# A change to a kernel

A Trainium2 kernel in raw Bass. Each change is traced through the code before it is run; then its result is given, and at the end why.

## The inputs

From the reference program:

~~~python
D_MODEL = 1024
BATCH = 1
SEQ = 512
DEPTH = 1
CTX_LEN = 256
GRID_W = 64
NA_HEADS = 8
HEAD_DIM = 64
NA_WIDTH = NA_HEADS * HEAD_DIM
NA_WIN_ROWS = 8
NA_WIN_COLS = 16
GM_GROUPS = 8
GM_CHUNK = 128
GM_WIDTH = D_MODEL // 2
GM_GROUP_DIM = GM_WIDTH // GM_GROUPS
PEER_HEADS = 8
PEER_N_KEYS = 128
PEER_EXPERTS = PEER_N_KEYS * PEER_N_KEYS
PEER_TOPK = 16
PEER_QDIM = 256
PEER_HALF = PEER_QDIM // 2
PEER_BLOCK = 128
ADA_CHUNKS = 6
EPS = 1e-6
NEG_INF = -1e30
IN_SPLITS = (NA_WIDTH, 2 * NA_WIDTH, 3 * NA_WIDTH, 3 * NA_WIDTH + GM_WIDTH,
             3 * NA_WIDTH + 2 * GM_WIDTH, 3 * NA_WIDTH + 2 * GM_WIDTH + D_MODEL)
IN_COLS = 3 * NA_WIDTH + 2 * GM_WIDTH + 2 * D_MODEL
ATT_HEADS = 8
ATT_KV_HEADS = 2
ATT_HEAD_DIM = 64
ATT_GROUP = ATT_HEADS // ATT_KV_HEADS
WINDOW = 128
ATT_BLOCK = 128
RET_HEADS = 4
RET_KEY_DIM = 128
RET_VAL_DIM = 256
RET_CHUNK = 128
D_FF = -(-8 * D_MODEL // (3 * 256)) * 256
ATT_Q_W = ATT_HEADS * ATT_HEAD_DIM
D_IN = sum(IN_WIDTHS)
def setup_inputs(seed=0):
    out = dict(first_inputs(seed))
    for name, value in second_inputs(seed + 1).items():
        if name != "x":
            out[name + "_2"] = value
    return out
def setup_inputs(seed=0):
    import zlib
    import numpy as np
    out = dict(_drawn_inputs(seed))
    spreads = {}
    factors = {'ctx': 4.958,
     'c_ctx': 3.24,
     'ada_b': 2.836,
     'norm1_g': 8.0,
     'norm2_g': 41.071,
     'na_rpb': 36.061,
     'gm_ln_g': 23.683,
     'gm_bs': 8.0,
     'final_g': 4.511,
     'norm_mix_2': 3.615,
     'att_sinks_2': 64.0,
     'ret_gn_gain_2': 8.0,
     'norm_ffn_2': 12.054,
     'final_norm_2': 8.012}
    for name, (base, spread) in spreads.items():
        noise = np.random.default_rng([zlib.crc32(name.encode()), seed]).standard_normal(out[name].shape)
        drawn = base * np.exp(spread * noise) if base else spread * noise
        out[name] = __import__('jax').numpy.asarray(drawn.astype(out[name].dtype))
    for name, factor in factors.items():
        out[name] = (out[name] * factor).astype(out[name].dtype)
    return out
~~~

## The kernel

This version passes the check below. Parts that the changes do not touch are left out, as marked.

~~~python
import math
from contextlib import ExitStack
import concourse.bass as bass
from concourse import mybir
F32 = mybir.dt.float32
FR = mybir.dt.float32r
U32 = mybir.dt.uint32
BF = mybir.dt.bfloat16
U16 = mybir.dt.uint16
ALU = mybir.AluOpType
ACT = mybir.ActivationFunctionType
AX_X = mybir.AxisListType.X
P = 128
D = 1024
KB = D // P
S = 512
TB = S // P
CTX = 256
R = 4
# ... lines 20 to 22 left out
NH = 8
SCALE = HD ** -0.5
# ... lines 25 to 29 left out
G0 = {}
NT = 0
for _name, _n in PARTS:
    G0[_name] = NT
# ... lines 34 to 36 left out
COLS = {}
# ... lines 38 to 43 left out
TD = TB - 1
FT = 16
FS = P // FT
SD = TD * P - FT
STEPS = SD // 4
ORDER = (TD, TD - 1, *range(TD - 1))
LEAD_IT = 9
GATE_IT = LEAD_IT + 1
# ... lines 52 to 66 stand in the diff
CONST0 = 48
MASKED = -3e38
class Tally:
# ... lines 70 to 76 left out
    def enter(self, reg, per):
        self.reg, self.per, self.first = reg, per, self.n
    def leave(self, times):
        assert self.n - self.first == self.per, (self.n - self.first, self.per)
        self.n, self.reg = self.first + self.per * times, None
# ... lines 82 to 86 left out
def build(nc, A, out):
    with ExitStack() as ctx:
        def sem(name):
            return ctx.enter_context(nc.semaphore(name))
        def allocator(stack):
            def tile(name, shape, dt=F32):
                big = 4 * math.prod(shape[1:]) >= 2048
                return stack.enter_context(nc.sbuf_tensor(name, shape, dt, align_bytes=1024 if big else 32))
            return tile
# ... lines 96 to 99 left out
        gsc = sb("gsc", [P, 3, KB])
        ident = sb("ident", [P, P])
        ones = sb("ones", [P, P])
        iota = sb("iota", [P, P])
        eps = sb("eps", [P, 1])
        eps2 = sb("eps2", [P, 1])
        fcol = sb("fcol", [P, 2, KB])
        rc = sb("rc", [P, TB])
# ... lines 108 to 111 left out
        rms, rstd = rr[:, 0, :], rr[:, 1, :]
        sc_row = rr[:, :, :].rearrange("p a b -> p (a b)")
        wraw = sb("wraw", [P, R, KB, P])
        whi = sb("whi", [P, R, KB, P], FR)
        wlo = sb("wlo", [P, R, KB, P], FR)
        X = sb("X", [P, KB, S])
        HH = sb("HH", [P, KB, S], FR)
        HL = sb("HL", [P, KB, S], FR)
        T = sb("T", [P, KB, S])
        m1 = ExitStack()
        a1 = allocator(m1)
        s2 = ExitStack()
        ada1 = allocator(s2)("ada1", [P, 16, D])
        s2.close()
        s2 = ExitStack()
# ... lines 127 to 133 left out
        s2 = ExitStack()
# ... lines 135 to 160 left out
        s2 = ExitStack()
        a2 = allocator(s2)
        SG = a2("SG", [P, 16, S])
# ... lines 164 to 169 left out
        GV = T[:, 4:8, :]
# ... lines 171 to 173 left out
        a1 = allocator(m1)
# ... lines 175 to 184 left out
        few_gates = a1("few_gates", [P, FT])
        few_wexp = a1("few_wexp", [P, FT])
        few_pick = a1("few_pick", [P, FT])
        s2 = ExitStack()
        a2 = allocator(s2)
        last = a2("last", [P, 2, NH, 16])
# ... lines 191 to 196 left out
        s2.close()
        s2 = ExitStack()
        a2 = allocator(s2)
        OI = a2("OI", [P, 8, P], FR)
# ... lines 201 to 207 stand in the diff
        SC = GS[:, 1, :, :].rearrange("p a b -> p (a b)").rearrange("p (b n k) -> p b n k", b=TB, n=16)
        keysT = T[:, 0:4, :].rearrange("p a b -> p (a b)").rearrange("p (n k) -> p n k", k=P)
        cand = T[:, 0:4, :].rearrange("p a b -> p (a b)").rearrange("p (h a b) -> p h a b", h=NH, a=16)
        small = T[:, 4:6, :].rearrange("p a b -> p (a b)").rearrange("p (t n a) -> p t n a", t=TB, n=16)
        tki = T[:, 6:8, :].rearrange("p a b -> p (a b)").bitcast(U32).rearrange("p (t n a) -> p t n a", t=TB, n=16)
        OJ = T[:, 0:4, :].rearrange("p q (t j) -> p q t j", j=P)
# ... lines 214 to 226 stand in the diff
        YFEW = T[:, 0:2, :].rearrange("p a b -> p (a b)")
        UROW = X[:, :, :].rearrange("p a b -> p (a b)").rearrange("p (n c) -> p n c", c=D)
        m1 = ExitStack()
        a1 = allocator(m1)
        ATH = a1("ATH", [P, 4, S], FR)
        ATL = a1("ATL", [P, 4, S], FR)
        OT = a1("OT", [P, 8, S])
        s2 = ExitStack()
        a2 = allocator(s2)
# ... lines 236 to 238 left out
        RV = a2("RV", [P, 4, D])
# ... lines 240 to 251 left out
        AE = flat[:, 0:1024].rearrange("p (b h k) -> p b h k", b=2, h=2)
# ... lines 253 to 256 left out
        s2 = ExitStack()
# ... lines 258 to 269 left out
        a1 = allocator(hid)
# ... lines 271 to 273 left out
        low_banks = ctx.enter_context(nc.psum_tensor("bank", [P, 4, S], F32))
        bank = [low_banks[:, b, :] for b in range(4)]
        x_row = low_banks[:, 2:4, :].rearrange("p b s -> p (b s)")
        pair = [ctx.enter_context(nc.psum_tensor(f"pair{b}", [P, 2, S], F32)) for b in range(2)]
# ... lines 278 to 284 left out
        act_dram = nc.dram_tensor("act_dram", (P, P, SD), F32).ap()
# ... lines 286 to 292 left out
        dot_act = sem("dot_act")
        row_added = sem("row_added")
        w_known = sem("w_known")
        w_hi = sem("w_hi")
        w_lo = sem("w_lo")
        tile_done = sem("tile_done")
        tile_evac = sem("tile_evac")
        ring_in = [sem(f"ring_in{s}") for s in range(R)]
        ada1_in = [sem(f"ada1_in{a}" + ("_or_gates" if a < 2 else "_or_few" if a < 6 else "")) for a in range(8)]
        gates_in = ada1_in[0:2]
        few_out, few_in, few_gate_out, few_gate_in = ada1_in[2:6]
        ada_used = sem("ada_used")
# ... lines 305 to 312 stand in the diff
        const2_in = sem("const2_in")
        n_eps = sem("n_eps")
        r_pv = sem("r_pv")
# ... lines 316 to 330 left out
        st_sum = sem("st_sum")
        st_root = sem("st_root")
# ... lines 333 to 399 left out
        g_out = [sem(f"g_out{b}") for b in range(2)]
        act_out = [sem(f"act_out{b}") for b in range(2)]
        pw = sem("pw")
        pw_hi = sem("pw_hi")
# ... lines 404 to 432 left out
        def bc(ap, axis, n):
            dims = [list(x) for x in ap.ap]
            dims.insert(axis, [0, n])
            return bass.AP(tensor=ap.tensor, offset=ap.offset, ap=dims)
# ... lines 437 to 455 left out
        def kept(j):
            return kept0[:, j - KEPT, :] if j < KEPT_GATES else kept1[:, j - KEPT_GATES, :]
# ... lines 458 to 461 left out
        def _(sp):
# ... lines 463 to 468 left out
            sp.dma_start(X[:, 0:4, :], A["x"][:, 0:4, :]).then_inc(x_in, 16)
# ... lines 470 to 482 left out
            def load_ada(a, slot):
# ... lines 484 to 487 left out
                sp.dma_start(adaw[:, slot, :], A["ada"][a - 16, :, :]).then_inc(ring_in[slot], 16)
# ... lines 489 to 515 left out
            sp.wait_ge(tile_evac, G0["wq"])
            sp.dma_start(x_dram[:, :, :], X[:, :, :]).then_inc(x_moved, 16)
# ... lines 518 to 526 left out
            def few_gates_over():
                sp.wait_ge(tk_gate, 1)
                sp.dma_start(few_gate_dram[:, :], gsel[few_tokens, TD - 1, :]).then_inc(few_gate_out, 16)
                sp.wait_ge(few_gate_out, 48)
                sp.dma_start(few_gates[:, :], few_gate_dram.rearrange("t (s f) -> (t s) f", f=FT)).then_inc(few_gate_in, 16)
            def store_g(b, part):
                sp.wait_ge(g_evac, min(b * 32 + 32, 2 * STEPS))
                sp.dma_start(gate_dram[8 * part:8 * part + 8, :, b, :].rearrange("g i c -> i g c"),
                             GS[:, b % 2, 32 * part:32 * part + 32, :].rearrange("p (g u) t -> p g (u t)", u=4))\
                    .then_inc(g_out[b % 2], 16)
            stored_at = [min(-(-16 * (b + 1) * GATE_TILES // STEPS), GATE_TILES) + 6 for b in range(2 * TD)]
            for n in range(GATE_TILES + TAIL):
# ... lines 539 to 541 left out
                for b in range(2 * TD):
                    if 0 <= n - stored_at[b] < 4:
                        store_g(b, n - stored_at[b])
# ... lines 545 to 551 stand in the diff
                sp.wait_ge(g_out[b], 64 * TD)
            for u in range(R):
                sp.wait_ge(act_out[u % 2], 16 * (u // 2 + 1))
# ... lines 555 to 560 left out
            for b in range(2):
                sp.wait_ge(act_out[b], 16 * KEPT // 2)
            def load_v(i, half, gates=True, stored=True):
                for u in range(R):
                    load_w(i * 4 + (G0["V"] + 4 + u), u)
                    if stored:
                        load_ag(i * 4 + (4 + u), u)
                if gates:
                    sp.wait_ge(pw_lo, i * 4 + 4)
                    load_gates(i + 2, half)
# ... lines 571 to 580 stand in the diff
                for u in range(4):
                    load_w(i * 4 + (G0["aq"] + u), u)
            sp.wait_ge(tile_evac, evac_before(G0["down"]))
            sp.dma_start(sc_row, bass.AP(tensor=A["fin"].tensor, offset=0, ap=[[0, P], [1, D]])).then_inc(fin_in, 16)
# ... lines 585 to 590 left out
        def _(pool):
            def lo(g, slot):
                pool.wait_ge(w_hi, g + 1)
                nc.gpsimd.tensor_tensor(wlo[:, slot, :, :].rearrange("p k c -> p (k c)"),
                                        wraw[:, slot, :, :].rearrange("p k c -> p (k c)"),
                                        whi[:, slot, :, :].rearrange("p k c -> p (k c)").bitcast(F32),
                                        ALU.subtract).then_inc(w_lo, 1)
# ... lines 598 to 608 left out
            def bias(pair):
                pool.dma_start(NB[:, pair % 2, :, :, :].rearrange("p h t k -> p (h t k)"), A["nab"][pair, :, :])\
                    .then_inc(bias_in[pair % 2], 16)
# ... lines 612 to 614 left out
            pool.dma_start(sc_row, bass.AP(tensor=A["c"].tensor, offset=0, ap=[[0, P], [1, D]])).then_inc(c2_in, 16)
# ... lines 616 to 618 left out
            for pair in range(2, 4):
                pool.wait_ge(na_add, 8 * (pair - 1))
# ... lines 621 to 643 left out
            def offsets_j(q):
                if q >= 4:
                    pool.wait_ge(og_ready, q - 3)
                nc.gpsimd.tensor_tensor(OJ[:, q % 4, :, :], bc(iota[:, :], 1, 4), bc(JTS[:, q * 4:q * 4 + 4], 2, P),
                                        ALU.subtract).then_inc(oj_ready, 1)
# ... lines 649 to 702 left out
        def _(act):
# ... lines 704 to 728 left out
            def root(b, dst, bias):
                nc.scalar.activation(dst, bank[b][:, :], ACT.Sqrt, bias=bias[:, 0:1], scale=1.0 / D).then_inc(st_root, 1)
# ... lines 731 to 752 left out
            def ada_rows(turn, c):
                act.wait_ge(ada_done, turn + 1)
                nc.scalar.activation(mrow[:, c, :], bank[7 - c // 2 * 2][:, :], ACT.Copy).then_inc(ada_row, 1)
# ... lines 756 to 773 left out
            for kb in range(KB):
                for ordered, tokens in ((HP, HH), (LP, HL)):
                    nc.scalar.activation(ordered[:, kb, :].rearrange("p (b r c) -> p r b c", b=TB, r=8),
                                         by_block(tokens[:, kb, :].bitcast(F32)), ACT.Copy).then_inc(v_blocks, 1)
# ... lines 778 to 782 left out
            def na_probs(n):
                for hh in range(2):
# ... lines 785 to 787 left out
                    nc.scalar.activation(E[:, n % 2, hh, :], bank[6 - 2 * (n % 2) + hh][:, :], ACT.Exp,
                                         bias=nmx[:, n % 3, hh:hh + 1], accum_out=nsum[:, n, hh:hh + 1])\
                        .then_inc(na_exp, 1)
            def na_evac(n):
                for hh in range(2):
# ... lines 793 to 795 left out
                    nc.scalar.activation(PT[:, n % 2, hh, :], bank[hh][:, :], ACT.Copy).then_inc(na_pt, 1)
            def na_high(m):
                act.wait_ge(na_y, m + 1)
                for dst, src in zip(by_token(YAH[:, m, :]), by_tile(Y[:, m, :, :].rearrange("p t q -> p (t q)"))):
                    ins = nc.scalar.activation(dst, src, ACT.Copy)
                ins.then_inc(na_hi, 1)
            na_probs(0)
            for b in range(TB):
# ... lines 804 to 807 left out
                nc.scalar.activation(VV[:, b, :], bank[b][:, :], ACT.Copy).then_inc(tile_evac, 1)
# ... lines 809 to 814 left out
            for u in range(4):
# ... lines 816 to 819 left out
                nc.scalar.activation(UT[:, u, :], bank[u][:, :], ACT.Gelu_apprx_tanh).then_inc(tile_evac, 1)
# ... lines 821 to 823 left out
            for b in (3, 2, 1, 0):
                nc.scalar.activation(GV[:, b, :], bank[4 + b][:, :], ACT.Gelu_apprx_tanh).then_inc(tile_evac, 1)
            act.wait_ge(gm_var, 4)
            nc.scalar.activation(st[:, 8:12], st[:, 4:8], ACT.Sqrt, bias=eps[:, 0:1]).then_inc(gm_root, 1)
# ... lines 828 to 833 left out
            for b in range(4):
                act.wait_ge(gm_y, b + 1)
                nc.scalar.activation(YBH[:, b, :], MX[:, b, :], ACT.Copy).then_inc(gm_hi, 1)
            for u in range(8):
                ahead(G0["pa"], u)
                if u >= 4:
                    for k in range(2):
                        kb = 2 * (u - 4) + k
                        act.wait_ge(mg_m, kb + 1)
                        nc.scalar.activation(HH[:, kb, :], T[:, kb, :], ACT.Copy).then_inc(mg_hi, 1)
# ... lines 844 to 849 left out
                    act.wait_ge(tile_evac, G0["out"] + u)
                    square(u - 1)
# ... lines 852 to 858 stand in the diff
                nc.scalar.activation(SC[:, :, n, :], bank[4 + n % 4].rearrange("p (b k) -> p b k", b=TB), ACT.Copy)\
                    .then_inc(sc_evac, 1)
            for n in range(16):
                ahead(G0["wq"], n)
                tile_ready(G0["wq"] + n)
                nc.scalar.activation(QP[:, n, :], bank[n % R], ACT.Copy).then_inc(tile_evac, 1)
# ... lines 865 to 869 left out
            for b in range(2):
                ins = nc.scalar.activation(sc_row[:, b * S:(b + 1) * S], x_row[:, b * S:(b + 1) * S], ACT.Copy)
            ins.then_inc(sc_evac, 1)
            for part, tokens in enumerate((HH, HL)):
                ins = nc.scalar.activation(few_tok[:, part, :, :].rearrange("p k (t s) -> p k t s", s=FS),
                                           bc(tokens[:, :, SD:TD * P].bitcast(F32), 3, FS), ACT.Copy)
            ins.then_inc(sc_evac, 1)
            def act_tile(j, u, evac_turns=None):
                tile_ready(j + G0["U"])
                if evac_turns is not None:
                    act.wait_ge(act_out[u % 2], evac_turns)
                nc.scalar.activation(actb[:, u % 2, :], bank[u % 2][:, 0:SD], ACT.Gelu_apprx_tanh).then_inc(tile_evac, 1)
                act.wait_ge(tile_evac, j + (G0["U"] + 1))
                act.dma_start(act_dram[j, :, :], actb[:, u % 2, :]).then_inc(act_out[u % 2], 16)
# ... lines 884 to 900 left out
            nc.scalar.activation(few_x, pair[0][:, :, :].rearrange("p b s -> p (b s)"), ACT.Copy).then_inc(sc_evac, 1)
# ... lines 902 to 905 left out
            def gate_high(h, stored=None):
                act.wait_ge(g_done, h + 1)
                if stored is not None:
                    act.wait_ge(g_out[h // 32 % 2], stored)
                t = 2 * (h % 32)
                high = bank[4 + h % 3].rearrange("p (t w j) -> p w j t", t=2, w=2)[:, 0]
                nc.scalar.activation(GS[:, h // 32 % 2, :, t:t + 2], high, ACT.Copy).then_inc(g_high, 1)
# ... lines 913 to 915 left out
            ahead(G0["U"], 4 * GATE_IT)
            for n in range(STEPS + 2):
# ... lines 918 to 920 left out
                for u in range(units(n) // 8, units(n + 1) // 8):
                    gate_tile(u)
                    if u < GATE_TILES - 1:
                        ahead(G0["U"], 4 * GATE_IT + u + 1)
            with act.Fori(GATE_IT + GATE_TILES // 4, KEPT // 4) as i:
                u_iteration(i)
            def act_kept(j):
# ... lines 928 to 940 stand in the diff
                    pw_tile(u - 1, u - 1)
                act_kept(124 + u)
            def dots_act(a, b):
                act.wait_ge(dot_done, b + FT)
                if a == 0:
                    nc.scalar.activation(acts[:, P:DOTS], dots[:, P:DOTS], ACT.Gelu_apprx_tanh)
                nc.scalar.activation(acts[:, a:b], dots[:, a:b], ACT.Gelu_apprx_tanh).then_inc(dot_act, 1)
            def v_tiles(i):
                for u in range(4):
                    ahead(G0["V"], u, i)
                    pw_tile(i * 4 + (u + 3), (u + 3) % R)
            dots_act(0, ACTS[0])
            with act.Fori(0, 12) as i:
                v_tiles(i)
            dots_act(ACTS[0], ACTS[1])
# ... lines 956 to 963 stand in the diff
            ahead(G0["V"] + 124, 1)
            ahead(G0["V"] + 124, 2)
            act.wait_ge(f_cols, 1)
            for kb in range(KB):
                act.wait_ge(res_done, kb + 1)
                nc.scalar.activation(HH[:, kb, :], X[:, kb, :], ACT.Identity, scale=fcol[:, 0, kb:kb + 1])\
# ... lines 970 to 975 left out
            act.wait_ge(st_sum, 1 + 1)
            root(7, rms, eps2)
# ... lines 978 to 981 left out
            def rv_rows(h):
# ... lines 983 to 985 left out
                for b in range(TB):
                    for i in range(2):
                        n = 2 * h + i
                        ins = nc.scalar.activation(RV[:, b, n * 256:(n + 1) * 256], bank[4 * h + b][:, i * 256:(i + 1) * 256],
                                                   ACT.Identity, scale=rc[:, b:b + 1], accum_out=rsum[:, b, n:n + 1])
                ins.then_inc(rv_raw, 1)
# ... lines 992 to 998 left out
            def at2_exp(n):
# ... lines 1000 to 1003 left out
                for hh in range(2):
                    ins = nc.scalar.activation(AE[:, n % 2, hh, k0:256], pair[n % 2][:, hh, k0:256], ACT.Exp,
                                               bias=ams[:, 0, n, hh:hh + 1], accum_out=ams[:, 1, n, hh:hh + 1])
                ins.then_inc(at_exp, 1)
            def at2_turned(n):
# ... lines 1009 to 1012 left out
                nc.scalar.activation(APT[:, n % 2, :, k0:256], pair[n % 2][:, :, 256 + k0:512], ACT.Copy).then_inc(at_pt, 1)
# ... lines 1014 to 1017 left out
            def ret_out(h):
                act.wait_ge(r_pv, 4 * h + 4)
                for vb in range(2):
                    ins = nc.scalar.activation(OT[:, 2 * h + vb, :], bank[2 + vb][:, :], ACT.Copy)
                ins.then_inc(r_oc, 1)
# ... lines 1023 to 1025 left out
            def at2_high(t):
                act.wait_ge(at_rows, t + 1)
                nc.scalar.activation(ATH[:, t, :], bank[t % 2][:, :], ACT.Copy).then_inc(at_hi, 1)
# ... lines 1029 to 1050 left out
            for k in range(8):
# ... lines 1052 to 1055 left out
                if k:
                    act.wait_ge(rg_mul, k)
                    nc.scalar.activation(RH[:, k - 1, :], T[:, k - 1, :], ACT.Copy).then_inc(rg_hi, 1)
            act.wait_ge(rg_mul, 8)
            nc.scalar.activation(RH[:, 7, :], T[:, 7, :], ACT.Copy).then_inc(rg_hi, 1)
# ... lines 1061 to 1075 left out
            for k in range(9):
                if k < 8:
                    ahead(G0["out2"], k)
                if k:
# ... lines 1080 to 1083 left out
                    nc.scalar.activation(HH[:, k - 1, :], X[:, k - 1, :], ACT.Identity,
                                         scale=col("ffn2", k - 1)).then_inc(raw_hi, 1)
# ... lines 1086 to 1112 left out
            def fin_scale(tb):
                act.wait_ge(fin_gain, tb + 1)
                act.wait_ge(fin_inv, tb + 1)
                nc.scalar.activation(four(T[:, 2 * tb + 1, :]), token_block(2 * tb + 1), ACT.Identity,
                                     scale=fin[:, 3, tb:tb + 1]).then_inc(fin_odd, 1)
            for tb in range(TB):
                fin_square(2 * tb)
                act.wait_ge(fin_sq, 3 * tb + 1)
                nc.scalar.activation(fin[:, 2, tb:tb + 1], fin[:, 0, tb:tb + 1], ACT.Identity, bias=eps[:, 0:1],
                                     scale=1.0 / D).then_inc(fin_sq, 1)
# ... lines 1123 to 1126 left out
                nc.scalar.activation(fin[:, 0, tb:tb + 1], fin[:, 1, tb:tb + 1], ACT.Sqrt, bias=fin[:, 2, tb:tb + 1],
                                     scale=1.0 / D).then_inc(fin_root, 1)
            fin_scale(TB - 1)
        @block.tensor
        def _(pe):
# ... lines 1132 to 1170 left out
            def sum_up(b, a, rows_, first=True, last=True):
                return pe.matmul(bank[b][:, :], rows_, a, start=first, stop=last)
            def norm_sum(width, added):
                pe.wait_ge(n_acc, added)
                pe.matmul(bank[4][:, 0:width], ones[:, :], T[:, 0, 0:width], start=True, stop=True).then_inc(n_sum, 1)
            def ada_half(c, half):
                pe.wait_ge(ada1_in[2 * c + half], 32)
                for p in (2 * half, 2 * half + 1):
                    for j in range(2):
                        r = 64 * (p % 2) + 32 * j
                        mm = pe.matmul(bank[7 - c // 2 * 2][r:r + 32, :], cpad[:, 2 * p + j, :],
                                       ada1[:, 4 * c + p, j * S:(j + 1) * S], start=(half == 0), stop=(half == 1))
                if half:
                    mm.then_inc(ada_done, 1)
# ... lines 1185 to 1187 left out
            def ada_turn(turn, c):
                pe.wait_ge(ada_row, turn + 1)
                a0, a1 = COLS["pick"]
# ... lines 1191 to 1193 left out
                mm.then_inc(ada_col, 1)
            def warm(n):
                pe.wait_ge(w_hi, 1)
                for _ in range(n):
                    pe.matmul(bank[2][:, :], whi[:, 0, 0, :], whi[:, 0, 0:4, :].rearrange("p k c -> p (k c)"), start=True, stop=True)
            def queries(tiles, half, blocks=range(4)):
                for kb in range(4 * half + blocks[0], 4 * half + blocks[-1] + 1):
                    pe.wait_ge(n_lo, kb + 1)
                    done = [three(bank[u][:, :], whi[:, u, kb, :], wlo[:, u, kb, :], HH[:, kb, :], HL[:, kb, :], kb == 0,
# ... lines 1203 to 1205 left out
                        mm.then_inc(tile_done, 1)
            pe.wait_ge(silu_c, 1)
            ada_half(0, 0)
# ... lines 1209 to 1221 stand in the diff
            pe.wait_ge(w_lo, G0["q"] + 3)
            queries((2,), 0)
            ada_turn(2, 1)
# ... lines 1225 to 1343 left out
            def layer(name, split, e0=0, xh=HH, xl=HL):
# ... lines 1345 to 1347 left out
                if COUNT[name] > 4:
                    with pe.Fori(1, COUNT[name] // 4) as i:
                        for u in range(4):
# ... lines 1351 to 1360 stand in the diff
                pe.wait_ge(tile_evac, G0["wq"] + n + 1)
                if n >= 4:
# ... lines 1363 to 1367 left out
            for n in range(2, 16):
                g = G0["wq"] + n
# ... lines 1370 to 1373 left out
            for kb in range(KB):
                for part, first in ((HH, True), (HL, False)):
                    mm = pe.matmul(x_row[:, kb * P:(kb + 1) * P], part[:, kb, TD * P:S].bitcast(F32), ident[:, :],
                                   start=first, stop=not first)
            mm.then_inc(sc_done, 1)
            def u_blocks(g, slot, kbs):
                for kb in kbs:
# ... lines 1381 to 1383 left out
                    mm = three(bank[slot % 2][:, 0:SD], whi[:, slot, kb, :], wlo[:, slot, kb, :], HH[:, kb, 0:SD],
                               HL[:, kb, 0:SD], kb == 0, kb == KB - 1)
                    if kb == KB - 1:
# ... lines 1387 to 1393 stand in the diff
                for part in range(2):
# ... lines 1395 to 1400 stand in the diff
            for u in range(3):
                u_tile(G0["U"] + 4 * LEAD_IT + u, u)
            pe.wait_ge(tk_gate, 1)
            pe.wait_ge(sc_evac, 19)
            for tb in range(TD):
                pe.transpose(bank[6][:, tb * P:(tb + 1) * P], gsel[:, tb, :], ident[:, :])
                pe.transpose(bank[4][:, tb * P:(tb + 1) * P], seli[:, tb, :], ident[:, :])
                mm = pe.transpose(bank[5][:, tb * P:(tb + 1) * P], selj[:, tb, :], ident[:, :])
            mm.then_inc(gt_turned, 1)
            u_tile(G0["U"] + 4 * LEAD_IT + 3, 3)
# ... lines 1411 to 1451 left out
            pe.wait_ge(row_added, V_ROWS.index(DOTS - 1) + 1)
# ... lines 1453 to 1458 left out
            pe.wait_ge(row_added, DOTS)
# ... lines 1460 to 1489 left out
            sum_up(7, SUMA, EPSONES, first=False).then_inc(st_sum, 1)
# ... lines 1491 to 1669 left out
        def _(v):
            chain = Tally()
            def then(ins):
                ins.then_inc(dve, 1)
                chain.add()
                v.wait_ge(dve, chain.at())
# ... lines 1676 to 1692 left out
            def reciprocal(dst, src, roots):
                v.wait_ge(st_root, roots)
                then(nc.vector.reciprocal(dst, src))
            def add_square(k, squared, added):
                v.wait_ge(st_sq, squared + k + 1)
                if k > 1:
                    v.wait_ge(st_acc, added + k - 1)
                nc.vector.tensor_tensor(T[:, 0, :], T[:, 0, :], T[:, k, :], ALU.add).then_inc(st_acc, 1)
# ... lines 1701 to 1753 left out
            def query_tile(u):
                v.wait_ge(tile_done, G0["q"] + u + 1)
                for dst, src in zip(by_tile(QT[:, u, :, :].rearrange("p t q -> p (t q)")), by_token(bank[u][:, :])):
                    ins = nc.vector.tensor_scalar(dst, src, SCALE, None, ALU.mult)
# ... lines 1758 to 1795 left out
            def na_low(m):
                v.wait_ge(na_hi, m + 1)
                for dst, src, high in zip(by_token(YAL[:, m, :]), by_tile(na_rows_of(m)), by_token(YAH[:, m, :])):
                    ins = nc.vector.tensor_tensor(dst, src, high.bitcast(F32), ALU.subtract)
                ins.then_inc(na_lo, 1)
# ... lines 1801 to 1805 left out
            nc.vector.reciprocal(ninv[:, :, :], nsum[:, :, :]).then_inc(na_inv, 1)
# ... lines 1807 to 1813 left out
            def ada_rows(a0, a1):
                for a in range(a0, a1):
                    v.wait_ge(ring_in[a % R], 16 * (a // R - 3))
# ... lines 1817 to 1819 left out
            for tb in range(TB):
                ins = nc.vector.bn_stats(bn[:, tb, :], GV[:, tb, :])
            then(ins)
            for tb in range(TB):
                ins = nc.vector.bn_aggr(st[:, 2 * tb + 16:2 * tb + 18], bn[:, tb, :])
# ... lines 1825 to 1829 left out
            for tb in range(TB):
                nc.vector.tensor_scalar(GV[:, tb, :], GV[:, tb, :], st[:, 2 * tb + 16:2 * tb + 17],
                                        st[:, 12 + tb:13 + tb], ALU.subtract, ALU.mult).then_inc(gm_vn, 1)
# ... lines 1833 to 1858 left out
            for u in range(4):
                v.wait_ge(tile_done, G0["pb"] + u + 1)
                nc.vector.tensor_tensor(SG[:, 8 + 2 * u, :], bank[u][:, :], SG[:, 8 + 2 * u, :], ALU.mult)
                ins = nc.vector.tensor_tensor(SG[:, 9 + 2 * u, :], bank[4 + u][:, :], SG[:, 9 + 2 * u, :], ALU.mult)
                ins.then_inc(tile_evac, 1)
# ... lines 1864 to 1871 left out
            def residual(ps, kb, gate):
                xk = X[:, kb, :]
                if gate is None:
                    return nc.vector.tensor_tensor(xk, ps, xk, ALU.add)
                return nc.vector.scalar_tensor_tensor(xk, ps, gate, xk, ALU.mult, ALU.add)
# ... lines 1877 to 1889 stand in the diff
            dotted = [0]
            def dot():
# ... lines 1892 to 1900 left out
            def sixteen(lists, values, indices, count, settled):
                for n in range(count):
                    ins = nc.vector.max(values(n)[:, 0:8], lists(n))
                settled(ins)
                for n in range(count):
                    ins = nc.vector.max_index(indices(n)[:, 0:8], values(n)[:, 0:8], lists(n))
                settled(ins)
                for n in range(count):
                    ins = nc.vector.match_replace(lists(n), values(n)[:, 0:8], lists(n), MASKED)
                settled(ins)
                for n in range(count):
                    ins = nc.vector.max(values(n)[:, 8:16], lists(n))
                settled(ins)
                for n in range(count):
                    ins = nc.vector.max_index(indices(n)[:, 8:16], values(n)[:, 8:16], lists(n))
# ... lines 1916 to 1920 left out
            def topk(n):
                tb = ORDER[n]
                turns = [0]
                def settled(ins):
                    ins.then_inc(dve, 1)
# ... lines 1926 to 1940 left out
                nc.vector.tensor_tensor(gsel[:, tb, :].rearrange("p (h k) -> p h k", h=NH), bv[:, :, :], bc(bv[:, :, 0], 2, 16),
                                        ALU.subtract).then_inc(tk_diff, 1)
# ... lines 1943 to 1968 left out
            nc.vector.tensor_scalar(which[:, 1, :], selj[:, TD, :], float(G0["V"] * P), None, ALU.add).then_inc(rows_known, 1)
            topk(1)
            first, second = seli[:, TD - 1, :], selj[:, TD - 1, :]
# ... lines 1972 to 1981 left out
            nc.vector.tensor_tensor(by_head, by_head, bc(hs[:, 1, :], 2, 16), ALU.mult).then_inc(tk_gate, 1)
            v.wait_ge(gt_turned, 1)
            nc.vector.tensor_copy(JTS[:, 0:SD], bank[5][:, 0:SD]).then_inc(j_rows, 1)
            nc.vector.tensor_copy(ITS[:, 0:SD], bank[4][:, 0:SD])
            then(nc.vector.tensor_copy(GHT[:, :], bank[6][:, 0:SD]))
            nc.vector.tensor_tensor(GLT[:, :], bank[6][:, 0:SD], GHT[:, :].bitcast(F32), ALU.subtract).then_inc(gt_split, 1)
            v.wait_ge(gt_split, 1)
            def window(i):
# ... lines 1990 to 1993 left out
                for w, gates in enumerate((GHT, GLT)):
                    ins = nc.vector.tensor_copy(gate_window[:, P:P + 2 * m].rearrange("p (n w t) -> p n w t", w=2, t=4)[:, :, w, :],
# ... lines 1996 to 2028 left out
            def lo(g, slot):
                v.wait_ge(w_hi, g + 1)
                nc.vector.tensor_tensor(wlo[:, slot, :, :].rearrange("p k c -> p (k c)"),
                                        wraw[:, slot, :, :].rearrange("p k c -> p (k c)"),
                                        whi[:, slot, :, :].rearrange("p k c -> p (k c)").bitcast(F32),
                                        ALU.subtract).then_inc(w_lo, 1)
            def expert_weights(i):
# ... lines 2036 to 2044 stand in the diff
                lo(G0["U"] + t, t % R)
                while dotted[0] < PSUM_DOTS + (t - U_POOL + 1) * tail_dots // (P - U_POOL):
                    dot()
            def pw_product(j, slot, peeled=False):
                if j < KEPT:
                    v.wait_ge(ring_in[slot], 128 + 16 * (j // R + 1))
                if j % 4 == 0:
# ... lines 2052 to 2067 stand in the diff
            nc.vector.tensor_tensor(fcol[:, 0, :], cols[:, a:a + KB], cols[:, b:b + KB], ALU.mult).then_inc(f_cols, 1)
            for u in range(3):
                pw_product(u, u, peeled=True)
# ... lines 2071 to 2075 left out
            v.wait_ge(dot_act, 1)
            v.wait_ge(few_gate_in, 48)
            then(nc.vector.tensor_tensor(few_wexp[:, :], acts[:, P:DOTS], few_gates[:, :], ALU.mult))
# ... lines 2079 to 2103 left out
            for kb in range(KB + 1):
# ... lines 2105 to 2107 left out
                if kb:
                    v.wait_ge(raw_hi, kb)
                    v.wait_ge(res_done, kb)
                    nc.vector.scalar_tensor_tensor(HL[:, kb - 1, :], X[:, kb - 1, :], fcol[:, 0, kb - 1:kb],
                                                   HH[:, kb - 1, :].bitcast(F32), ALU.mult, ALU.subtract).then_inc(raw_lo, 1)
# ... lines 2113 to 2125 left out
            v.wait_ge(st_root, 1 + 1)
            nc.vector.reciprocal(rstd, rms).then_inc(mx_r, 1)
# ... lines 2128 to 2138 left out
            nc.vector.tensor_copy(rc[:, :], bank[7][:, 0:TB]).then_inc(mx_rc, 1)
# ... lines 2140 to 2156 left out
            def at2_mask(n):
                t, a = n // 4, n % 4
                v.wait_ge(at_s, n + 1)
                if n == 0:
                    v.wait_ge(alibi_in, 16 * DOTS // R + 16)
# ... lines 2162 to 2239 left out
            for k in range(8):
                g = G0["ga2"] + k
                scaled_tile(g, T[:, k, :], g % R).then_inc(tile_evac, 1)
                ins = nc.vector.scalar_tensor_tensor(X[:, k, :], X[:, k, :], col("fin1", k), rms, ALU.mult, ALU.mult)
# ... lines 2244 to 2417 left out
~~~

## The check

Each version is built for the chip and then run in the instruction-level simulator with its race detector on. The run must end, and the outputs must be finite and agree with the reference within bounds. A version can fail by a data race, a semaphore race, a deadlock, NaN or inf, wrong values, a read of memory that it has not written, or a refusal by the build. The simulator fills memory that was never written with NaN and refuses most reads of bytes that still belong to an earlier tile.

## Change 1, to the kernel above

~~~diff
--- before.py
+++ after.py
@@ -52,15 +52,15 @@
 GATE_TILES = 60
 TAIL = P - 4 * GATE_IT - GATE_TILES
 U_POOL = 4 * GATE_IT + GATE_TILES + 3
-FETCH_AT = 11
+FETCH_AT = 13
 DOTS_TOP = (0, 6, 11, 11)
 TOP_DOTS = sum(DOTS_TOP)
 GATE_DOT = 3
 PSUM_DOTS = TOP_DOTS + STEPS // GATE_DOT
 U_DOTS = 96
 DOTS = P + FT
-V_DOT_TILES = [j for j in range(P) if j % 2][:DOTS - U_DOTS]
-ACTS = (60, 100, P)
+V_DOT_TILES = [9 * m // 4 + 1 for m in range(48)][:DOTS - U_DOTS]
+ACTS = (60, 100, 116, P)
 V_ROWS = [k for j in range(P) for k in ((j, P + (j + 1) // (FS - 1) - 1) if (j + 1) % (FS - 1) == 0 and (j + 1) // (FS - 1) <= FT else (j,))]
 KEPT = 112
 KEPT_GATES = 120
@@ -201,7 +201,7 @@
         OG = a2("OG", [P, 2, 2, 4, P], FR)
         s2.close()
         s2 = ExitStack()
-        kept0 = allocator(s2)("kept0", [P, KEPT_GATES - KEPT, SD])
+        kept0 = allocator(s2)("kept0", [P, KEPT_GATES - KEPT, TD * P])
         s2.close()
         m1.close()
         QP = GS[:, 0, :, :].rearrange("p a b -> p (a b)").rearrange("p (n t) -> p n t", t=S)
@@ -214,13 +214,13 @@
         ITS, JTS = T[:, 4, :], T[:, 5, :]
         m1 = ExitStack()
         a1 = allocator(m1)
-        AJ = a1("AJ", [P, R, SD])
+        AJ = a1("AJ", [P, R, TD * P])
         GJ = a1("GJ", [P, 2, 4 * TD * P])
         WH = a1("WH", [P, R, SD], FR)
         WL = a1("WL", [P, R, SD], FR)
         VROW = a1("VROW", [P, R, D])
         YROW = a1("YROW", [P, D])
-        kept1 = a1("kept1", [P, P - KEPT_GATES, SD])
+        kept1 = a1("kept1", [P, P - KEPT_GATES, TD * P])
         m1.close()
         few_x = T[:, 6:8, :].rearrange("p a b -> p (a b)")
         few_tok = T[:, 0:4, :].rearrange("p (a k) (b c) -> p a (k b) c", a=2, c=P)
@@ -305,8 +305,8 @@
         n_acc = sem("n_acc")
         ada_done = sem("ada_done")
         ada_row = sem("ada_row")
-        ada_col = sem("ada_col")
-        n_rows = sem("n_rows")
+        ada_col = sem("ada_col_or_n2_row")
+        n_rows = sem("n_rows_or_n2_inverse")
         c_in = sem("c_in")
         x_in = sem("x_in")
         const_in = sem("const_in")
@@ -545,7 +545,7 @@
             def load_ag(j, slot, peeled=False):
                 if not peeled:
                     sp.wait_ge(pw_lo, j - R + 1)
-                sp.dma_start(AJ[:, slot, :], act_dram[j, :, :]).then_inc(ring_in[slot], 16)
+                sp.dma_start(AJ[:, slot, 0:SD], act_dram[j, :, :]).then_inc(ring_in[slot], 16)
             def load_gates(g, half):
                 sp.dma_start(GJ[:, half, :], gate_dram[g, :, :, :].rearrange("i b c -> i (b c)")).then_inc(gates_in[half], 16)
             for b in range(2):
@@ -571,10 +571,11 @@
             with sp.Fori(0, 12) as i:
                 for half in range(2):
                     load_v(i * 2 + half, half)
-            load_v(24, 0)
+            for i in range(24, 28):
+                load_v(i, i % 2)
             sp.wait_ge(dot_done, DOTS)
             sp.dma_start(X[:, :, :], x_dram[:, :, :]).then_inc(x_moved, 16)
-            for i in range(25, 31):
+            for i in range(28, 31):
                 load_v(i, i % 2, i < 30, i + 1 < KEPT // 4)
             n = (NT - G0["aq"]) // 4
             with sp.Fori(0, n) as i:
@@ -852,7 +853,9 @@
             act.wait_ge(tile_evac, G0["out"] + KB)
             square(KB - 1)
             act.wait_ge(st_sum, 1)
-            root(4, rms, eps)
+            for b in range(2):
+                ins = nc.scalar.activation(rc[:, 2 * b:2 * b + 2], pair[b][:, :, 0], ACT.Sqrt, bias=eps[:, 0:1], scale=1.0 / D)
+            ins.then_inc(st_root, 1)
             norm_apply(S, lambda kb: mod[:, 24 + kb, 0:1], HH)
             def scores_out(n):
                 act.wait_ge(sc_done, n + 1)
@@ -928,13 +931,13 @@
                 tile_ready(j + G0["U"])
                 if j == KEPT_GATES:
                     act.wait_ge(g_out[1], 64 * TD)
-                nc.scalar.activation(kept(j), bank[j % 2][:, 0:SD], ACT.Gelu_apprx_tanh).then_inc(tile_evac, 1)
+                nc.scalar.activation(kept(j)[:, 0:SD], bank[j % 2][:, 0:SD], ACT.Gelu_apprx_tanh).then_inc(tile_evac, 1)
             for j in range(KEPT, 124):
                 ahead(G0["U"], j)
                 act_kept(j)
             def pw_tile(j, slot):
                 act.wait_ge(pw, j + 1)
-                nc.scalar.activation(WH[:, slot, :], AJ[:, slot, :], ACT.Copy).then_inc(pw_hi, 1)
+                nc.scalar.activation(WH[:, slot, :], AJ[:, slot, 0:SD], ACT.Copy).then_inc(pw_hi, 1)
             for u in range(4):
                 ahead(G0["U"], 124 + u)
                 if u:
@@ -956,8 +959,11 @@
             with act.Fori(12, 24) as i:
                 v_tiles(i)
             dots_act(ACTS[1], ACTS[2])
+            with act.Fori(24, 28) as i:
+                v_tiles(i)
+            dots_act(ACTS[2], ACTS[3])
             load_roots()
-            with act.Fori(24, 31) as i:
+            with act.Fori(28, 31) as i:
                 v_tiles(i)
             ahead(G0["V"] + 124, 0)
             pw_tile(127, 127 % R)
@@ -1209,13 +1215,11 @@
             pe.wait_ge(const_in, CONST0)
             norm_sum(S, KB - 1)
             ada_half(0, 1)
+            ada_half(2, 0)
+            ada_half(2, 1)
             ada_turn(0, 0)
-            ada_half(2, 0)
-            warm(4)
-            ada_half(2, 1)
-            warm(1)
             ada_turn(1, 2)
-            warm(6)
+            warm(7)
             pe.wait_ge(w_lo, G0["q"] + 2)
             queries((0, 1), 0)
             ada_chunk(1)
@@ -1351,10 +1355,27 @@
                             t = G0[name] + u
                             columns(i * 4 + t, t % R, i * 4 + (t - e0), xh, xl).then_inc(tile_done, 1)
             layer("out", (mg_lo, 0))
+            def token_sums(k, first):
+                for tb in range(TB):
+                    mm = pe.matmul(bank[4 + tb][:, 0:1], T[:, k, tb * P:(tb + 1) * P], ones[:, 0:1], start=first, stop=not first)
+                return mm
+            def unread(n):
+                for _ in range(n):
+                    pe.matmul(bank[2][:, :], whi[:, G0["wq"] % R, 0, :], whi[:, G0["wq"] % R, 0:4, :].rearrange("p k c -> p (k c)"),
+                              start=True, stop=True)
             pe.wait_ge(st_acc, KB - 2)
-            sum_up(4, T[:, 0, :], ones[:, :], last=False)
+            token_sums(0, True)
+            pe.wait_ge(w_hi, G0["wq"] + 1)
+            pe.wait_ge(tile_evac, G0["out"] + KB - 1)
+            unread(3)
             pe.wait_ge(st_sq, KB)
-            sum_up(4, T[:, KB - 1, :], ones[:, :], first=False).then_inc(st_sum, 1)
+            token_sums(KB - 1, False).then_inc(st_sum, 1)
+            unread(2)
+            pe.wait_ge(n_rows, KB + 1)
+            for tb in range(TB):
+                mm = pe.matmul(bank[6][:, tb * P:(tb + 1) * P], bc(rc[:, tb], 1, P), ident[:, :], start=True, stop=True)
+            mm.then_inc(ada_col, 1)
+            unread(7)
             column_pair(G0["wq"], G0["wq"], (n_lo, 2 * KB))
             pe.wait_ge(keys_in, 16)
             def scores(n):
@@ -1387,7 +1408,7 @@
                         mm.then_inc(tile_done, 1)
             def u_tile(g, slot):
                 u_blocks(g, slot, range(KB))
-            for u in range(4):
+            for u in range(2):
                 u_tile(G0["U"] + u, u)
             pe.wait_ge(sc_evac, 18)
             for kb in range(KB):
@@ -1395,6 +1416,8 @@
                     mm = pe.matmul(bank[4 + kb // 4][:, kb % 4 * P:(kb % 4 + 1) * P], few_tok[:, part, kb, :], ident[:, :],
                                    start=(part == 0), stop=(part == 1))
             mm.then_inc(sc_done, 1)
+            for u in range(2, 4):
+                u_tile(G0["U"] + u, u)
             with pe.Fori(1, LEAD_IT) as i:
                 for u in range(4):
                     u_tile(i * 4 + (G0["U"] + u), u)
@@ -1877,13 +1900,15 @@
             for k in range(8):
                 v.wait_ge(tile_done, G0["out"] + k + 1)
                 residual(bank[k % R][:, :], k, mod[:, 16 + k, 0:1]).then_inc(tile_evac, 1)
-                if k >= 2:
-                    add_square(k - 1, 0, 0)
-            reciprocal(rstd, rms, 1)
+                if 1 <= k < KB - 1:
+                    add_square(k, 0, 0)
+            v.wait_ge(st_root, 1)
+            nc.vector.reciprocal(rc[:, :], rc[:, :]).then_inc(n_rows, 1)
             v.wait_ge(gsc_ready, 2)
+            v.wait_ge(ada_col, 5)
             for kb in range(KB + 1):
                 if kb < KB:
-                    nc.vector.scalar_tensor_tensor(T[:, kb, :], X[:, kb, :], gsc[:, 2, kb:kb + 1], rstd, ALU.mult,
+                    nc.vector.scalar_tensor_tensor(T[:, kb, :], X[:, kb, :], gsc[:, 2, kb:kb + 1], bank[6][:, :], ALU.mult,
                                                    ALU.mult).then_inc(n_scaled, 1)
                 if kb:
                     low_block(kb - 1, S, HH, HL, lambda kb: mod[:, 24 + kb, 0:1])
@@ -2036,9 +2061,10 @@
                 four_acts, gates = acts[:, 4 * i:4 * i + 4], gsel[:, TD, :][:, 4 * i:4 * i + 4]
                 if i:
                     v.wait_ge(row_added, V_ROWS.index(4 * i - 1) + 1)
-                v.wait_ge(dot_act, 1 + (4 * i + 4 > ACTS[0]) + (4 * i + 4 > ACTS[1]))
+                v.wait_ge(dot_act, 1 + sum(4 * i + 4 > k for k in ACTS[:3]))
                 nc.vector.tensor_tensor(wexp[:, :], four_acts, gates, ALU.mult).then_inc(w_known, 1)
                 v.wait_ge(w_known, i + 1)
+            then(nc.vector.memset(kept0[:, :, SD:TD * P], 0.0))
             v.wait_ge(w_lo, G0["U"] + U_POOL)
             tail_dots = U_DOTS - PSUM_DOTS
             for t in range(U_POOL, P):
@@ -2052,16 +2078,18 @@
                     v.wait_ge(gates_in[j // 4 % 2], 32 + 16 * (j // 8 + 1))
                 if not peeled:
                     v.wait_ge(tile_done, j + (G0["V"] - R + 1))
-                given = AJ[:, slot, :] if j < KEPT else kept(j)
+                acts_j = AJ[:, slot, :].rearrange("p (b t) -> p b t", t=64)
                 gates_j = GJ[:, j // 4 % 2, :].rearrange("p (b u t) -> p b u t", u=4, t=64)[:, :, j % 4, :]
-                b = SD // 64
-                nc.vector.tensor_tensor(AJ[:, slot, 64 * b:SD], given[:, 64 * b:SD], gates_j[:, b, 0:SD - 64 * b], ALU.mult)
-                whole = [z[:, 0:64 * b].rearrange("p (b t) -> p b t", t=64) for z in (AJ[:, slot, :], given)]
-                nc.vector.tensor_tensor(whole[0], whole[1], gates_j[:, 0:b, :], ALU.mult).then_inc(pw, 1)
+                given = acts_j if j < KEPT else kept(j).rearrange("p (b t) -> p b t", t=64)
+                nc.vector.tensor_tensor(acts_j, given, gates_j, ALU.mult).then_inc(pw, 1)
             def pw_low(j, slot):
                 v.wait_ge(pw_hi, j + 1)
-                nc.vector.tensor_tensor(WL[:, slot, :], AJ[:, slot, :], WH[:, slot, :].bitcast(F32), ALU.subtract)\
+                nc.vector.tensor_tensor(WL[:, slot, :], AJ[:, slot, 0:SD], WH[:, slot, :].bitcast(F32), ALU.subtract)\
                     .then_inc(pw_lo, 1)
+            v.wait_ge(g_out[0], 64 * TD)
+            v.wait_ge(g_out[1], 64 * TD)
+            nc.vector.memset(kept1[:, :, SD:TD * P], 0.0)
+            then(nc.vector.memset(AJ[:, :, SD:TD * P], 0.0))
             a = COLS["fin1"][0]
             nc.vector.tensor_tensor(fcol[:, 1, :], cols[:, a:a + KB], cols[:, a:a + KB], ALU.mult)
             b = COLS["mix2"][0]
~~~

### Trace

1. The hunks, in order.
- Constants: `FETCH_AT` 13, new `V_DOT_TILES`, four-part `ACTS`.
- `kept0`, `AJ`, `kept1` widen from SD=368 to TD*P=384 columns.
- `ada_col` and `n_rows` are renamed for a second use.
- `load_ag` fills `AJ[:, slot, 0:SD]`.
- SP: `load_v(24, 0)` becomes a loop 24..27, the X reload moves after it, and the last loop is 28..30.
- ACT: the norm-2 root goes into `rc` from `pair[b]`. `act_kept` and `pw_tile` are sliced to SD. V loops are split at 28 with a fourth `dots_act`.
- PE: ada halves reordered; token sums in banks 4..7, `unread` in bank 2, the inverse row in bank 6; U tiles 2, 3 follow the few-token matmuls.
- Vector: `add_square` one tile earlier, reciprocal on `rc`, bank 6 read directly, memsets of padding columns, one product per tile.

2. Ada reorder. `ada_half(2, ...)` writes bank 7-2=5, `ada_half(0, ...)` bank 7. `ada_done` reaches 1 after (0,1) and 2 after (2,1), the order of the turns. ACT's `ada_rows` waits for `turn + 1`, so each turn still gets its own row. `warm(7)` writes bank 2, while `queries((0, 1), 0)` use banks 0 and 1. The bank of `ada_turn` is left out.

3. Norm sums. `add_square(k)` runs for k=1..6, six `st_acc` increments, and PE waits for 6. Square 7 is added by PE after `st_sq` 8. Could Vector and ACT block each other? Square k needs `tile_evac` of residual k, which Vector has issued before `add_square(k)`, so no cycle shows. A token sum has stationary T [128 features, 128 tokens] and moving ones [128, 1], giving [128, 1] in bank 4+tb column 0. Each bank holds one group, start then stop, and `unread` goes to bank 2, whose last tile (out+6) is evacuated at `tile_evac` out+7.

4. Inverse row. ACT reads `pair[b][:, :, 0]` after `st_sum` 1, Vector inverts `rc` after `st_root` 1, and PE waits for `n_rows` 9. The stationary operand is rc[:, tb] with step 0 and the moving one `ident`, so out[m, n] = rc[n]. Four complete groups lie in bank 6 on disjoint columns; a later start clears bits only, as the Trainium skill's page "PSUM — Partial Sum Buffer" states, so finished data stay. Vector reads X from SBUF and bank 6 from PSUM: a single PSUM tensor input. Scores reuse bank 6 only after `n_lo` 3*KB, which follows the last scaled block through ACT and Vector. The totals 4 and 8 for the earlier `ada_col` and `n_rows` increments rest on left-out lines, though four chunks and eight rows fit them.

5. U order. Few-token matmuls need `sc_evac` 18 = 16 + 2, and ACT reaches that before `act_tile`. U tiles 0 and 1 use banks 0 and 1, with nothing else in them. Banks 4 and 5 were evacuated with the scores. This order closes.

6. Space and padding. `kept0`: 8*384*4 = 12288 bytes, equal to OI 4096 plus OG 8192. AJ is 6144 bytes and 1024-aligned, so GJ keeps its offset. `kept1` starts at 51200 from AJ and ends at 63488, under the 65536 bytes of GS. AJ and `kept1` are memset after both `g_out` reach 64*3=192. GJ's block 5, t 48..63, comes from GS half 1, still holding block 3's finite values; the zero factors give zeros, and `pw_tile` reads only 0:SD. The ordering of the `kept0` memset behind the last gate matmul is in left-out Vector lines.

7. Dots. The last dot tile is 9*47//4+1 = 106. `dots_act` waits are 76, 116, 132, 144. The last is reached after tile 106, while ACT has issued `pw_tile` up to 27*4+6=114. `expert_weights(29)` needs `dot_act` 4, and four calls give four. Counts agree.

8. SP loads. The signature is `load_v(i, half, gates=True, stored=True)`. The old loop passed `stored` as `i + 1 < KEPT // 4`, that is i+1 < 28: true at i=25 and 26, false at i=27. The new loop calls `load_v(i, i % 2)` for i=24..27 with the default. At i=24 it loads AJ for 100..103; at i=26, for 108..111. At i=27 `if stored: load_ag(i * 4 + (4 + u), u)` runs with j = 112, 113, 114, 115. Does `act_dram` hold those rows?

9. ACT stores through `act_tile`; `u_iteration` ends before KEPT // 4 = 28, so j=111 is the last. From 112 `act_kept` writes `kept(j)` in SBUF and issues no DMA. SP's own totals, `16 * KEPT // 2` for each `act_out`, also count 112 stores. Rows 112..115 of `act_dram` are never written, so the extra loads fetch NaN fill.

10. Who else touches AJ then? `load_ag(112, 0)` waits for `pw_lo` 109, which frees slot 0 after tile 108. Vector's `pw_product(112, 0)` takes `given` from `kept(112)` and writes `AJ[:, 0, :]`. Its ring wait is under `if j < KEPT`, false for 112; the other waits are `gates_in` and `tile_done` of V tile 108. Could one of these imply that the AJ load has landed? `load_gates(29, 1)` of the same `load_v(27)` comes after it, but on other semaphores and for tiles 116..119. Product 112's own gates come from `load_v(26)`, issued before. `tile_done` of V+108 depends on neither.

11. Could a weight wait order it? `tile_done` V+108 concerns weights loaded four tiles earlier, and the Trainium skill's page "DMA: Bandwidth & Descriptors" says that two DMAs through one engine are unordered without a completion semaphore. So the DMA write of AJ[:, 0, 0:368] and Vector's write of AJ[:, 0, 0:384], followed by ACT's and Vector's reads, are unordered. Slots 1, 2 and 3 are alike for 113..115. If the DMA lands after the product, NaN enters WH and WL.

12. `FETCH_AT` is used only in left-out lines; nothing printed judges it.

13. Weighing. The extra load at i=27 is certain. Its missing order against product 112 holds on every schedule, and the race detector should report it. The DMA reading unwritten DRAM starts slightly earlier, so a refusal of that read, or NaN reaching the output, are the alternatives. The forecast is a data race on AJ first.

Verdict before the run: it fails with a data race (chance of passing: 4 in 100).

### Result

The version produced NaN or inf.

~~~text
NonfiniteError: act_dram has 47104 nan elements, 100%
~~~

## Trying a fix

Steps 8 and 9 found it. The message's 47104 elements are P * SD = 128 * 368, one whole `act_dram` row, 112 being the first fetched by `load_v(27, 1)`. Only the new 24..27 loop lost the `stored` test; the 28..30 loop keeps it.

~~~diff
--- before.py
+++ after.py
@@ -573,5 +573,5 @@
                     load_v(i * 2 + half, half)
             for i in range(24, 28):
-                load_v(i, i % 2)
+                load_v(i, i % 2, stored=i + 1 < KEPT // 4)
             sp.wait_ge(dot_done, DOTS)
             sp.dma_start(X[:, :, :], x_dram[:, :, :]).then_inc(x_moved, 16)
~~~

The flag is true for i = 24, 25 and 26, so rows 100 to 111 still load, and false at 27, so rows 112 to 115 are not fetched and the unordered writes to `AJ` vanish too. Weight and gate loads keep their counts. The remaining risk is a fault hidden so far: the order of the padding memsets against readers in left-out lines, or the reuse of bank 6. Passing is likely. Chance of passing: 87 in 100.

The patched version passed the check.

The pass confirms that the loads of rows 112 to 115 were the fault, and shows none hidden behind it. It does not test the padding memsets or the reuse of bank 6 alone, and the patched version was not run on a chip. The patch cures the fault: the four loads are gone, with no wait added. It gives up nothing of the change: the 24..27 loop and the later X reload stay.

## Why change 1 failed

A row of a scratch DRAM tensor such as `act_dram` holds data only after something has stored it; the simulator fills never-written memory with NaN. Before the change, `i + 1 < KEPT // 4` gave 28 < 28, False, at i=27.

A chip has no NaN fill, but these loads would write leftover DRAM bytes into `AJ`. A late landing could replace the product before `pw_tile` or `pw_low` reads it. That harm is possible on a chip, not run.

The trace in hindsight. Steps 8 and 9 reached the real cause. Step 13 went wrong in the ranking: "The forecast is a data race on AJ first". It assumed, unchecked, that the race detector reports before the simulator objects to the DMA's source, although the same step noted that the read "starts slightly earlier".

The printed message shows that order for this run. In this run `load_ag(112, 0)` was refused at its read of `act_dram[112]` before its own write to `AJ` met anything. The unwritten read is certain on every schedule; the overlap on `AJ` comes from the later write of the same load.

The race named in steps 10 and 11 is absent from the patched version, since the loads of 112 to 115 are gone. No run reported it.

To carry over. When a loop range is split and a call loses an argument computed from the index, evaluate the old expression at every moved index against the new default. If the extra load reads rows that nobody stores, rank that read before a race at its destination with an access that runs after the load.
